# Attention value product regrouped: hi and lo probabilities streamed under one stationary load, halves summed afterwards, new semaphores up to the output projection

A Trainium2 kernel in raw Bass, reviewed for correctness before it was run.

## The reference

~~~python
import math
import jax, jax.numpy as jnp
from jax import lax
import numpy as np
D_MODEL = 2048
BATCH = 1
SEQ = 256
DEPTH = 2
D_MIX = D_MODEL
D_POOL = D_MIX // 2
POOL_WINDOWS = (2, 4, 8, 16)
N_POOL_GROUPS = len(POOL_WINDOWS)
POOL_C = D_POOL // N_POOL_GROUPS
N_HEADS = 8
NOPE_DIM = 128
ROPE_DIM = 64
V_DIM = 128
D_ATT = N_HEADS * V_DIM
Q_LORA = D_MODEL // 4
KV_LORA = D_MODEL // 4
ROPE_THETA = 10000.0
Q_BLOCK = 128
D_IN = D_POOL + Q_LORA + KV_LORA + ROPE_DIM
D_FF = 5632
CONV_W = 3
PLE_DIM = 256
EPS = 1e-6
kernel_name = 'hybrid_pool_mla_convffn_ple'
def rms_norm(x, g):
    xf = x.astype(jnp.float32)
    y = xf * lax.rsqrt(jnp.mean(xf * xf, axis=-1, keepdims=True) + EPS)
    return (y * g.astype(jnp.float32)).astype(x.dtype)
def rope_tables(positions):
    inv_freq = 1.0 / (ROPE_THETA ** (jnp.arange(0, ROPE_DIM, 2, dtype=jnp.float32) / ROPE_DIM))
    ang = positions.astype(jnp.float32)[..., None] * inv_freq
    return jnp.cos(ang), jnp.sin(ang)
def apply_rope(x, cos, sin):
    half = x.shape[-1] // 2
    xf = x.astype(jnp.float32)
    x1, x2 = xf[..., :half], xf[..., half:]
    return jnp.concatenate([x1 * cos - x2 * sin, x2 * cos + x1 * sin], axis=-1).astype(x.dtype)
def multiscale_pool(u, pool_w, pool_scale):
    B, S, _ = u.shape
    uf = u.astype(jnp.float32)
    cs = jnp.cumsum(uf, axis=1)
    t = jnp.arange(S)
    outs = []
    for g, w in enumerate(POOL_WINDOWS):
        c = cs[..., g * POOL_C:(g + 1) * POOL_C]
        lag = jnp.pad(c, ((0, 0), (w, 0), (0, 0)))[:, :S]
        cnt = jnp.minimum(t + 1, w).astype(jnp.float32)[None, :, None]
        outs.append((c - lag) / cnt)
    pooled = jnp.stack(outs, axis=2)
    diff = (pooled - uf.reshape(B, S, N_POOL_GROUPS, POOL_C)).astype(u.dtype)
    y = jnp.einsum('bsgc,gcd->bsgd', diff, pool_w).reshape(B, S, D_POOL)
    return y * pool_scale
def latent_attention(c_q, c_kv, k_rope_raw, cos, sin, q_norm_g, w_uq, kv_norm_g, w_ukv):
    B, S, _ = c_q.shape
    q = (rms_norm(c_q, q_norm_g) @ w_uq).reshape(B, S, N_HEADS, NOPE_DIM + ROPE_DIM)
    q_nope = q[..., :NOPE_DIM]
    q_rope = apply_rope(q[..., NOPE_DIM:], cos[:, :, None], sin[:, :, None])
    kv = (rms_norm(c_kv, kv_norm_g) @ w_ukv).reshape(B, S, N_HEADS, NOPE_DIM + V_DIM)
    k_nope, v = kv[..., :NOPE_DIM], kv[..., NOPE_DIM:]
    k_rope = apply_rope(k_rope_raw, cos, sin)
    scale = 1.0 / math.sqrt(NOPE_DIM + ROPE_DIM)
    nb = S // Q_BLOCK
    qn = q_nope.reshape(B, nb, Q_BLOCK, N_HEADS, NOPE_DIM).transpose(1, 0, 2, 3, 4)
    qr = q_rope.reshape(B, nb, Q_BLOCK, N_HEADS, ROPE_DIM).transpose(1, 0, 2, 3, 4)
    k_pos = jnp.arange(S)
    def block(args):
        qn_b, qr_b, bi = args
        s = (jnp.einsum('bqhd,bkhd->bhqk', qn_b, k_nope).astype(jnp.float32)
             + jnp.einsum('bqhr,bkr->bhqk', qr_b, k_rope).astype(jnp.float32)) * scale
        q_pos = bi * Q_BLOCK + jnp.arange(Q_BLOCK)
        s = jnp.where(q_pos[:, None] >= k_pos[None, :], s, -jnp.inf)
        pr = jax.nn.softmax(s, axis=-1).astype(v.dtype)
        return jnp.einsum('bhqk,bkhd->bqhd', pr, v)
    out = lax.map(block, (qn, qr, jnp.arange(nb)))
    return out.transpose(1, 0, 2, 3, 4).reshape(B, S, D_ATT)
def causal_depthwise_conv(x, w, b):
    C = x.shape[-1]
    y = lax.conv_general_dilated(x, w[:, None, :].astype(x.dtype), window_strides=(1,),
                                 padding=[(CONV_W - 1, 0)],
                                 dimension_numbers=('NWC', 'WIO', 'NWC'),
                                 feature_group_count=C)
    return y + b
def conv_gated_ffn(x, w_up, conv_w, conv_b, w_down):
    gu = x @ w_up
    gate, up = gu[..., :D_FF], gu[..., D_FF:]
    gate = causal_depthwise_conv(gate, conv_w, conv_b)
    return (jax.nn.silu(gate) * up) @ w_down
def setup_inputs(seed: int = 0) -> dict:
    key = jax.random.key(seed)
    ks = jax.random.split(key, 24)
    f32 = jnp.float32
    def nrm(k, shape, fan_in):
        return jax.random.normal(k, shape, f32) * (fan_in ** -0.5)
    def gain(k, shape):
        return 1.0 + 0.02 * jax.random.normal(k, shape, f32)
    return {
        'x': jax.random.normal(ks[0], (BATCH, SEQ, D_MODEL), f32),
        'p': jax.random.normal(ks[1], (DEPTH, BATCH, SEQ, PLE_DIM), f32),
        'positions': jnp.broadcast_to(jnp.arange(SEQ, dtype=jnp.int32), (BATCH, SEQ)),
        'norm_mix_g': gain(ks[2], (DEPTH, D_MODEL)),
        'w_in': nrm(ks[3], (DEPTH, D_MODEL, D_IN), D_MODEL),
        'pool_w': nrm(ks[4], (DEPTH, N_POOL_GROUPS, POOL_C, POOL_C), POOL_C),
        'pool_scale': gain(ks[5], (DEPTH, D_POOL)),
        'q_norm_g': gain(ks[6], (DEPTH, Q_LORA)),
        'w_uq': nrm(ks[7], (DEPTH, Q_LORA, N_HEADS * (NOPE_DIM + ROPE_DIM)), Q_LORA),
        'kv_norm_g': gain(ks[8], (DEPTH, KV_LORA)),
        'w_ukv': nrm(ks[9], (DEPTH, KV_LORA, N_HEADS * (NOPE_DIM + V_DIM)), KV_LORA),
        'w_out': nrm(ks[10], (DEPTH, D_MIX, D_MODEL), D_MIX),
        'norm_ffn_g': gain(ks[11], (DEPTH, D_MODEL)),
        'w_up': nrm(ks[12], (DEPTH, D_MODEL, 2 * D_FF), D_MODEL),
        'conv_w': nrm(ks[13], (DEPTH, CONV_W, D_FF), CONV_W),
        'conv_b': 0.01 * jax.random.normal(ks[14], (DEPTH, D_FF), f32),
        'w_down': nrm(ks[15], (DEPTH, D_FF, D_MODEL), D_FF),
        'norm_ple_g': gain(ks[16], (DEPTH, D_MODEL)),
        'w_ple': nrm(ks[17], (DEPTH, PLE_DIM, D_MODEL), PLE_DIM),
        'w_ple_gate': nrm(ks[18], (DEPTH, D_MODEL, D_MODEL), D_MODEL),
        'final_norm_g': gain(ks[19], (D_MODEL,)),
    }
def reference(x, p, positions, norm_mix_g, w_in, pool_w, pool_scale, q_norm_g, w_uq,
              kv_norm_g, w_ukv, w_out, norm_ffn_g, w_up, conv_w, conv_b, w_down,
              norm_ple_g, w_ple, w_ple_gate, final_norm_g):
    cos, sin = rope_tables(positions)
    o1 = D_POOL
    o2 = o1 + Q_LORA
    o3 = o2 + KV_LORA
    h = x
    for i in range(DEPTH):
        u = rms_norm(h, norm_mix_g[i]) @ w_in[i]
        y_pool = multiscale_pool(u[..., :o1], pool_w[i], pool_scale[i])
        y_att = latent_attention(u[..., o1:o2], u[..., o2:o3], u[..., o3:], cos, sin,
                                 q_norm_g[i], w_uq[i], kv_norm_g[i], w_ukv[i])
        h = h + jnp.concatenate([y_pool, y_att], axis=-1) @ w_out[i]
        h = h + conv_gated_ffn(rms_norm(h, norm_ffn_g[i]), w_up[i], conv_w[i], conv_b[i], w_down[i])
        gate = jax.nn.sigmoid(rms_norm(h, norm_ple_g[i]) @ w_ple_gate[i])
        h = h + (p[i] @ w_ple[i]) * gate
    return rms_norm(h, final_norm_g)
_drawn_inputs = setup_inputs
def setup_inputs(seed=0):
    import zlib
    import numpy as np
    out = dict(_drawn_inputs(seed))
    spreads = {}
    factors = {'norm_mix_g': 3.844,
     'pool_scale': 3.944,
     'q_norm_g': 8.0,
     'kv_norm_g': 8.0,
     'norm_ffn_g': 3.499,
     'conv_b': 8.0,
     'norm_ple_g': 8.0,
     'final_norm_g': 2.917}
    for name, (base, spread) in spreads.items():
        noise = np.random.default_rng([zlib.crc32(name.encode()), seed]).standard_normal(out[name].shape)
        drawn = base * np.exp(spread * noise) if base else spread * noise
        out[name] = __import__('jax').numpy.asarray(drawn.astype(out[name].dtype))
    for name, factor in factors.items():
        out[name] = (out[name] * factor).astype(out[name].dtype)
    return out
~~~

## The kernel before

This version passed the check below.

Parts that the change does not touch are left out, as marked.

~~~python
from contextlib import ExitStack
import numpy as np
import concourse.bass as bass
from concourse import mybir
P = 128
F32 = mybir.dt.float32
F32R = mybir.dt.float32r
I32 = mybir.dt.int32
ACT = mybir.ActivationFunctionType
ALU = mybir.AluOpType
POOL_WINDOWS = (2, 4, 8, 16)
HEADS, NOPE, ROPE, VDIM = 8, 128, 64, 128
THETA = 10000.0
EPS = 1e-6
MASKED = -3.0e38
CHUNK = 2048
HALF = CHUNK // 2
RAW_SLOTS = 4
HALF_SLOTS = 6
AHEAD = 4
PAD = max(POOL_WINDOWS)
DVE_REDUCED = 18
BLK = 512
LATE = (6, 6, 4)
T_BANKS = 4
ACC_UNIT = 4
JOB_UNIT = 8
ROWS_JOBS = 5
P_JOBS = 4
WARM = 14
WARM_MORE = 5
# ... lines 32 to 88 left out
def build(nc, x, p, positions, norm_mix_g, w_in, pool_w, pool_scale, q_norm_g, w_uq, kv_norm_g, w_ukv,
          w_out, norm_ffn_g, w_up, conv_w, conv_b, w_down, norm_ple_g, w_ple, w_ple_gate, final_norm_g, out):
    L, D, _ = w_in.shape
    S = x.shape[1]
    D_FF = w_down.shape[1]
    D_POOL = pool_scale.shape[1]
    LORA = w_uq.shape[1]
    PLE = w_ple.shape[1]
    TT = S // P
    plan = layer_plan(D, D_FF)
    N_BLK, UNITS, KT = plan["n_blk"], plan["units"], plan["kt"]
    CH, BL, JB = plan["chunk"], plan["block"], plan["job"]
    CHUNKS, BLOCKS, JOBS = plan["chunks"], plan["blocks"], plan["jobs"]
    LKT = LORA // P
    PKT = D_POOL // P
    UNIT_CHUNKS = 3 * (KT // 4)
    UNIT_HALVES = 2 * UNIT_CHUNKS
    SCALE = float(NOPE + ROPE) ** -0.5
    LW = (LORA + ROPE) // 2
    KVR = LORA - LW
# ... lines 109 to 112 left out
    JS, JT, JY = head_jobs(JB["heads"])
    LAST = plan["last"]
    FFN_JOBS = JB["p"] - JB["ffn"]
    POOL_JOBS = 4
    TURNS = JOBS - POOL_JOBS - (ROWS_JOBS - 1) - FFN_JOBS - (P_JOBS - 1)
# ... lines 118 to 123 left out
    G_MIX, G_FFN, G_PLE = 0, KT, 2 * KT
    POOL_S = 3 * KT
    FKT = D_FF // P
    TAP = [POOL_S + PKT + t * FKT for t in range(3)]
    BIAS = TAP[2] + FKT
    G_Q = BIAS + FKT
    G_KV = G_Q + LKT
    N_PRM = G_KV + LKT
    ROWS_G = 3 * KT + PKT
    with ExitStack() as ctx:
        def sb(name, shape, dt=F32, scope=ctx):
            return scope.enter_context(nc.sbuf_tensor(name, shape, dt))
        def sem(name):
            return ctx.enter_context(nc.semaphore(name))
# ... lines 138 to 168 left out
        C_D, C_LORA, C_EPS, C_POWER, C_HALF = range(5)
# ... lines 170 to 181 left out
            red = sb("red", [P, 2, TT, ROPE // 2], scope=scope)
            table_word = sb("table_word", [P, 1], scope=scope)
        with ExitStack() as scope:
            with ExitStack() as early:
                lat = sb("lat", [P, 2, TT, BLK], scope=early)
                kr_tok = sb("kr_tok", [P, TT, P], scope=early)
                kr_in = sb("kr_in", [P, TT, ROPE], scope=early)
                kr_tmp = sb("kr_tmp", [P, 2, TT, ROPE // 2], scope=early)
                sq_lat = sb("sq_lat", [P, TT, BLK], scope=early)
            with ExitStack() as early:
                qr_tok = sb("qr_tok", [P, TT, BLK], scope=early)
                qr_tmp = sb("qr_tmp", [P, 2, BLK // 2], scope=early)
            v = (sb("v_hi", [P, TT, HEADS * VDIM], F32R, scope=scope),
                 sb("v_lo", [P, TT, HEADS * VDIM], F32R, scope=scope))
            q_both = sb("q_both", [P, HEADS // 2, 2, S], F32R, scope=scope)
            with ExitStack() as early:
                u_pool = [sb(f"u_pool{i}", [P, 4, PAD + S], scope=early) for i in range(2)]
            prob = sb("prob", [P, 2, 3 * P], scope=scope)
            pt = (sb("pt_hi", [P, 3 * P], F32R, scope=scope), sb("pt_lo", [P, 3 * P], F32R, scope=scope))
        with ExitStack() as scope:
            gate_f = sb("gate_f", [P, 4, S], scope=scope)
            up_f = sb("up_f", [P, 4, S], scope=scope)
            conv = sb("conv", [P, 4, S], scope=scope)
            rstd_row = sb("rstd_row", [P, S], scope=scope)
            sb("below_p", [P, 3, S], scope=scope)
            gt = (sb("gt_hi", [P, 4, S], F32R, scope=scope), sb("gt_lo", [P, 4, S], F32R, scope=scope))
            p_tok = sb("p_tok", [P, TT, PLE], scope=scope)
            ppt = (sb("ppt_hi", [P, 2, S], F32R, scope=scope), sb("ppt_lo", [P, 2, S], F32R, scope=scope))
            sq_h = sb("sq_h", [P, TT, BLK], mybir.dt.bfloat16, scope=scope)
        with ExitStack() as scope:
            pw = sb("pw", [P, 2, TT, 2 * BLK], scope=scope)
            sg = sb("sg", [P, 2, TT, BLK], scope=scope)
        acc = [ctx.enter_context(nc.psum_tensor(f"acc{i}", [P, 2, BLK], F32)) for i in range(2)]
        tps = ctx.enter_context(nc.psum_tensor("tps", [P, T_BANKS, BLK], F32))
        raw_landed = [sem(f"raw_landed{i}") for i in range(RAW_SLOTS)]
        first_landed = sem("first_landed")
        quarter_landed = sem("quarter_landed")
# ... lines 219 to 227 left out
        acc_free = [sem(f"acc_free{i}") for i in range(2)]
        t_ready = sem("t_ready")
        t_done = sem("t_done")
        x_landed = [sem(f"x_landed{i}") for i in range(N_BLK)]
        mix_landed = sem("mix_landed")
# ... lines 233 to 251 left out
        lat_hi = sem("lat_hi")
        kr_out = sem("kr_out")
        kr_step = sem("kr_step")
        kr_hi = sem("kr_hi")
        u_lo = sem("u_lo")
        win_step = sem("win_step")
        diff_done = sem("diff_done")
        diff_hi = sem("diff_hi")
        diff_lo = sem("diff_lo")
        qr_step = sem("qr_step")
        qr_hi = sem("qr_hi")
        qk_hi = sem("qk_hi")
        v_hi = sem("v_hi")
        ypool_hi = sem("ypool_hi")
        s_ready = sem("s_ready")
        e_done = sem("e_done")
        p_rec = sem("p_rec")
        p_norm = sem("p_norm")
        s_sum = sem("s_sum")
        pt_hi = sem("pt_hi")
        y_hi = sem("y_hi")
        rows_wide = sem("rows_wide")
        rows_done = sem("rows_done")
        gate_step = sem("gate_step")
        up_done = sem("up_done")
        gate_lo = sem("gate_lo")
        up_lo = sem("up_lo")
        conv_step = sem("conv_step")
        silu_done = sem("silu_done")
        conv_done = sem("conv_done")
        tanh_done = sem("tanh_done")
        g_done = sem("g_done")
        g_hi = sem("g_hi")
        g_lo = sem("g_lo")
        p_hi = sem("p_hi")
        ple_step = sem("ple_step")
        fin_done = sem("fin_done")
# ... lines 289 to 294 left out
        LAT_Q, LAT_KV = 0, LKT
        DIFF = 2 * LKT
        Q_T, K_T = 0, HEADS
        HJ = KT // 2
        SQ = N_BLK - 1
        STEPS = 4 + 2 + 2 + 4 + 5
        WIN_STEPS = 1 + 2 * (2 + 1) + sum(w.bit_length() for w in POOL_WINDOWS)
# ... lines 302 to 321 left out
        def _(sp):
# ... lines 323 to 344 left out
            def load_rows():
                for i, g in ((1, norm_ffn_g), (2, norm_ple_g)):
                    sp.dma_start(rows_g[KT * i:KT * (i + 1)], g.rearrange("l (k p) -> k l p", p=P)).then_inc(
                        rows_landed, 16)
                sp.dma_start(rows_g[POOL_S:POOL_S + PKT], pool_scale.rearrange("l (k p) -> k l p", p=P)).then_inc(
                    rows_landed, 16)
            def rows(w, l, k0, nk, cols, n):
# ... lines 352 to 440 left out
        def _(pool):
# ... lines 442 to 470 left out
            for c0, g in ((G_Q, q_norm_g), (G_KV, kv_norm_g)):
                pool.dma_start(prm_all[:, 0:L, c0:c0 + LKT], g.rearrange("l (p k) -> p l k", k=LKT)).then_inc(
                    lat_landed, 16)
            def factor(done, src, dst, n_terms, step0, halved=False):
                k = 0
                pool.wait_ge(rstd_done, done + 1)
# ... lines 477 to 536 left out
        def _(act):
# ... lines 538 to 541 left out
            def split(l, m):
# ... lines 543 to 551 left out
                at, n = span(m)
                copy(w_hi[:, half_of(m), 0:n], raw[:, c % RAW_SLOTS, at:at + n], ACT.Copy).then_inc(hi_done, 1)
            def steps(l, a, b):
                for m in range(a, b):
# ... lines 556 to 558 left out
            def gained(l, job, dst, kt, gain, done):
                act.wait_ge(t_ready, turned(l, job))
                for i in range(2):
                    ins = copy(dst[0][:, kt + i, :], tps[:, job % T_BANKS, i * S:(i + 1) * S], ACT.Copy,
# ... lines 563 to 567 left out
            act.wait_ge(w_used, 1)
            copy(w_hi[:, 0, 0:BLK], raw[:, 0, 0:BLK], ACT.Copy).then_inc(quarter_hi, 1)
            act.wait_ge(prm_ready, 1)
            mix_job(0, 0)
            act.wait_ge(first_landed, 16)
            copy(w_hi[:, 0, BLK:HALF], raw[:, 0, BLK:HALF], ACT.Copy).then_inc(hi_done, 1)
            split(0, 1)
            for i in range(1, 4):
# ... lines 576 to 603 left out
            def whole(l, b, bank, dst, done):
                copy(dst, acc[b % 2][:, bank, :], ACT.Copy).then_inc(done, 1)
            for l in range(L):
                if l > 0:
# ... lines 608 to 668 left out
                steps(l, 20, 26)
                act.wait_ge(t_ready, turned(l, JB["kr"]))
                bank = tps[:, JB["kr"] % T_BANKS, 0:S]
                copy(k_hi[:, :], bank, ACT.Copy).then_inc(kr_hi, 1)
                for i in range(2):
                    gained(l, JB["ckv"] + i, xb, LAT_KV + 2 * i, G_KV + 2 * i, lat_hi)
                steps(l, 26, 28)
                def pooled(i):
                    u = u_pool[i][:, :, PAD:PAD + S]
                    if i == 0:
                        for k in range(2):
                            b = BL["pool"] + k
                            block_ready(act, l, b)
                            copy(u[:, 2 * k:2 * k + 2, :], acc[b % 2][:, :, S:2 * S], ACT.Copy).then_inc(u_lo, 1)
                    else:
                        halves_used(act, l, 2 * CH["pool"] + 15)
                        copy(u[:, 0:3, :], tps[:, 1:4, S:2 * S], ACT.Copy).then_inc(u_lo, 1)
                        copy(u[:, 3, :], tps[:, 0, S:2 * S], ACT.Copy).then_inc(u_lo, 1)
                def diffs(i, k):
                    act.wait_ge(diff_done, 4 * l + 2 * i + k + 1)
                    kt = DIFF + 4 * i + 2 * k
                    copy(xb[0][:, kt:kt + 2, :], u_pool[i][:, 2 * k:2 * k + 2, PAD:PAD + S], ACT.Copy).then_inc(
                        diff_hi, 1)
                pooled(0)
# ... lines 693 to 698 left out
                def qk(b, kt, number=None):
# ... lines 700 to 703 left out
                    for k in range(2):
                        copy(xa[0][:, kt + 2 * k:kt + 2 * k + 2, :], acc[b % 2][:, k, :].rearrange(
                            "p (a b) -> p a b", b=S), ACT.Copy).then_inc(qk_hi, 1)
                qk(BL["qnope"], Q_T, 1)
                steps(l, 40, 42)
# ... lines 709 to 713 left out
                for i in range(2):
                    job = JB["qrope"] + i
                    act.wait_ge(t_ready, turned(l, job))
                    pair = tps[:, job % T_BANKS, :].rearrange("p (a b) -> p a b", b=S)
                    copy(q_both[0:ROPE, 2 * i:2 * i + 2, 0, :], pair[0:ROPE], ACT.Copy)
                    copy(q_both[ROPE:P, 2 * i:2 * i + 2, 1, :], pair[ROPE:P], ACT.Copy).then_inc(qr_hi, 1)
                def value(i):
                    b = BL["v"] + i
# ... lines 722 to 729 left out
                value(0)
                steps(l, 46, 48)
                value(1)
                steps(l, 48, 50)
                def pool_rows(n):
                    b = BL["poolw"] + n
                    block_ready(act, l, b)
                    for k in range(4):
                        kt = 4 * n + k
                        copy(xb[0][:, kt, :], acc[b % 2][:, k // 2, (k % 2) * S:(k % 2 + 1) * S], ACT.Copy,
                             scale=scalar_of(POOL_S + kt)).then_inc(ypool_hi, 1)
                for i in range(HEADS + 2):
                    if i == 0:
                        pool_rows(0)
                    if i == HEADS + 1:
                        steps(l, 49 + i, 50 + i)
                    if i >= 2:
                        act.wait_ge(t_ready, turned(l, JY[i - 2]))
                        copy(xb[0][:, PKT + i - 2, :], tps[:, JY[i - 2] % T_BANKS, 0:S], ACT.Copy).then_inc(y_hi, 1)
                    if 1 <= i <= HEADS:
                        act.wait_ge(t_ready, turned(l, JT[i - 1]))
                        copy(pt[0][:, :], tps[:, JT[i - 1] % T_BANKS, 0:3 * P], ACT.Copy).then_inc(pt_hi, 1)
                    if i < HEADS:
                        act.wait_ge(s_ready, HEADS * l + i + 1)
                        copy(prob[:, i % 2, 0:P], prob[:, i % 2, 0:P], ACT.Exp, bias=nmx[:, i % 2, 0:1],
                             scale=SCALE, accum_out=psums[:, i % 2, 0:1])
                        copy(prob[:, i % 2, P:3 * P], prob[:, i % 2, P:3 * P], ACT.Exp, bias=nmx[:, i % 2, 1:2],
                             scale=SCALE, accum_out=psums[:, i % 2, 1:2]).then_inc(e_done, 1)
                    if i == 1:
                        pool_rows(1)
                        steps(l, 50, 51)
                    elif 1 < i <= HEADS:
                        steps(l, 49 + i, 50 + i)
                def norm_job(job0, i, dst, gain):
                    gained(l, job0 + i, dst, 2 * i, gain + 2 * i, hT_hi)
                def out_job(j):
                    for i in (2 * j, 2 * j + 1):
                        norm_job(JB["ffn_norm"], i, xa, G_FFN)
                steps(l, 59, 66)
                squares(l, 0, 1)
                out_job(0)
                steps(l, 66, 70)
                squares(l, 1, 2)
                out_job(1)
                steps(l, 70, 78)
                squares(l, 2, 3)
                out_job(2)
# ... lines 777 to 779 left out
                def split_u(l, v, m):
# ... lines 781 to 785 left out
                    copy(w_hi[:, half_of(m), :], raw[:, c % RAW_SLOTS, (m % 2) * HALF:(m % 2 + 1) * HALF],
                         ACT.Copy).then_inc(hi_done, 1)
                def unit(l, u, v, with_down):
                    m0 = 2 * CH["ffn"] + (16 if with_down else 0)
# ... lines 790 to 793 left out
                    if with_down:
                        go(0, 2)
                        halves_used(act, l, m0 - 1, v)
                        act.wait_ge(g_done, UNITS * l + u)
                        copy(gt[0][:, :, :], conv[:, :, :], ACT.Copy).then_inc(g_hi, 1)
                    go(2, 9)
                    for k in range(2):
                        block_ready(act, l, b0 + k, v)
                        copy(gate_f[:, 2 * k:2 * k + 2, :], acc[k][:, :, S:2 * S], ACT.Copy).then_inc(gate_lo, 1)
                    go(9, 13)
                    act.wait_ge(conv_done, UNITS * l + u + 1)
# ... lines 805 to 807 left out
                    act.wait_ge(g_done, UNITS * l + u)
                    copy(up_f[:, :, :], tps[:, :, S:2 * S], ACT.Copy).then_inc(up_lo, 1)
                    if with_down:
                        go(17, 24)
# ... lines 812 to 814 left out
                act.wait_ge(g_done, UNITS * l + UNITS)
                copy(xa[0][:, 0:4, :], conv[:, :, :], ACT.Copy).then_inc(g_hi, 1)
                d0 = 2 * (CHUNKS - plan["n_blk"] * 4 - 2 - N_BLK)
                def ple_job(j):
                    for i in (2 * j, 2 * j + 1):
                        norm_job(JB["ple_norm"], i, xb, G_PLE)
                steps(l, d0, d0 + 1)
                act.wait_ge(t_ready, turned(l, JB["p"]))
                copy(ppt[0][:, :, :].rearrange("p a b -> p (a b)"), tps[:, JB["p"] % T_BANKS, :], ACT.Copy).then_inc(
                    p_hi, 1)
                steps(l, d0 + 1, d0 + 3)
                e0 = d0 + 2 * N_BLK
                def pw_out(i):
                    for k in range(2):
# ... lines 829 to 833 left out
                        for t in range(TT):
                            copy(pw[:, i, t, k * BLK:(k + 1) * BLK], acc[b % 2][:, t, :], ACT.Copy).then_inc(
                                acc_free[b % 2], 1)
                def gate_tanh(j):
# ... lines 838 to 882 left out
            def scale_rows(t):
                act.wait_ge(rstd_done, 5 * L + 2 + t)
                act.wait_ge(fin_gained, 2)
                copy(h_g[:, t, 0:2 * BLK], h_g[:, t, 0:2 * BLK], ACT.Copy, scale=rstd["final"][:, t:t + 1]).then_inc(
                    fin_wide, 1)
            last_tanh(L - 1, 0)
# ... lines 889 to 899 left out
        def _(dve):
# ... lines 901 to 938 left out
            def gained(l, job, dst, kt, gain, hi_sem, value):
                dve.wait_ge(hi_sem, value)
                for i in range(2):
                    ins = lo(dst[1][:, kt + i, :], tps[:, job % T_BANKS, i * S:(i + 1) * S], dst[0][:, kt + i, :],
                             scalar_of(gain + i))
                ins.then_inc(t_done, 1)
            def mix_job(l, i):
                gained(l, JB["mix"] + i, xa, 2 * i, G_MIX + 2 * i, hT_hi, 3 * HJ * l + i + 1)
# ... lines 947 to 992 left out
            for l in range(L):
# ... lines 994 to 1046 left out
                bank = tps[:, JB["kr"] % T_BANKS, 0:S]
                dve.tensor_copy(mix_row[:, :], tps[:, JB["kr"] % T_BANKS, S:2 * S]).then_inc(win_step, 1)
                lo(k_lo[0:ROPE, 0, :], bank[0:ROPE], k_hi[0:ROPE, :])
                lo(k_lo[ROPE:P, 1, :], bank[ROPE:P], k_hi[ROPE:P, :]).then_inc(t_done, 1)
                for i in range(2):
                    gained(l, JB["ckv"] + i, xb, LAT_KV + 2 * i, G_KV + 2 * i, lat_hi, 4 * l + 3 + i)
# ... lines 1053 to 1154 left out
                for i in range(2):
                    job = JB["qrope"] + i
                    dve.wait_ge(qr_hi, 2 * l + i + 1)
                    two = lambda x: x[:, 2 * i:2 * i + 2, :].rearrange("p a b -> p (a b)")
                    pair = tps[:, job % T_BANKS, :].rearrange("p (a b) -> p a b", b=S)
                    heads = q_both[:, 2 * i:2 * i + 2, :, :]
                    lo(heads[ROPE:P, :, 0, :], pair[0:ROPE], heads[0:ROPE, :, 0, :])
                    lo(heads[0:ROPE, :, 1, :], pair[ROPE:P], heads[ROPE:P, :, 1, :]).then_inc(t_done, 1)
                def value(i):
                    b = BL["v"] + i
                    for t in range(TT):
                        dve.wait_ge(v_hi, 4 * l + 2 * i + t + 1)
                        lo(v[1][:, t, i * BLK:(i + 1) * BLK], acc[b % 2][:, t, :],
                           v[0][:, t, i * BLK:(i + 1) * BLK]).then_inc(acc_free[b % 2], 1)
                value(0)
                steps(l, 46, 47)
                diffs(1, 0)
                diffs(1, 1)
                steps(l, 47, 48)
                value(1)
                def pool_rows(n):
                    b = BL["poolw"] + n
                    for i in range(4):
                        kt = 4 * n + i
                        if i % 2 == 0:
                            dve.wait_ge(ypool_hi, PKT * l + kt + 2)
                        ins = lo(xb[1][:, kt, :], acc[b % 2][:, i // 2, (i % 2) * S:(i % 2 + 1) * S],
                                 xb[0][:, kt, :], scalar_of(POOL_S + kt))
                        if i % 2:
                            ins.then_inc(acc_free[b % 2], 1)
                for i in range(HEADS + 2):
                    k = i % 2
                    if i < HEADS:
                        bank = tps[:, JS[i] % T_BANKS]
                        dve.wait_ge(t_ready, turned(l, JS[i]))
                        dve.sem_inc(scores_seen, 1)
                        dve.tensor_tensor(prob[:, k, 0:P], bank[:, P:2 * P], mask[:, P:2 * P], ALU.add).then_inc(
                            s_sum, 1)
                        dve.tensor_tensor_reduce(prob[:, k, P:3 * P], bank[:, 2 * P:4 * P], mask[:, :], 1.0, MASKED,
                                                 ALU.add, ALU.max, mx[:, k, 1:2])
                        dve.wait_ge(s_sum, HEADS * l + i + 1)
                        dve.tensor_tensor_reduce(prob[:, k, 0:P], bank[:, 0:P], prob[:, k, 0:P], 1.0, MASKED,
                                                 ALU.add, ALU.max, mx[:, k, 0:1]).then_inc(t_done, 1)
                        dve.wait_ge(t_done, JOBS * l + JS[i] + 1 + T_BANKS)
                        dve.tensor_scalar(nmx[:, k, :], mx[:, k, :], -SCALE, None, ALU.mult).then_inc(s_ready, 1)
                    if i == 0:
                        steps(l, 48, 49)
                        pool_rows(0)
                    if i == HEADS + 1:
                        steps(l, 49 + i, 50 + i)
                    if i >= 2:
                        dve.wait_ge(y_hi, HEADS * l + i - 1)
                        lo(xb[1][:, PKT + i - 2, :], tps[:, JY[i - 2] % T_BANKS, 0:S],
                           xb[0][:, PKT + i - 2, :]).then_inc(t_done, 1)
                    if 1 <= i <= HEADS:
                        dve.wait_ge(pt_hi, HEADS * l + i)
                        lo(pt[1][:, :], tps[:, JT[i - 1] % T_BANKS, 0:3 * P], pt[0][:, :]).then_inc(t_done, 1)
                    if i < HEADS:
                        dve.wait_ge(e_done, HEADS * l + i + 1)
                        dve.reciprocal(prec[:, k, :], psums[:, k, :]).then_inc(p_rec, 1)
                        dve.wait_ge(p_rec, HEADS * l + i + 1)
                        dve.tensor_scalar(prob[:, k, 0:P], prob[:, k, 0:P], prec[:, k, 0:1], None, ALU.mult)
                        dve.tensor_scalar(prob[:, k, P:3 * P], prob[:, k, P:3 * P], prec[:, k, 1:2], None,
                                          ALU.mult).then_inc(p_norm, 1)
                    if i == 0:
                        steps(l, 49, 50)
                    elif i == 1:
                        pool_rows(1)
                        steps(l, 50, 51)
                    elif i <= HEADS:
                        steps(l, 49 + i, 50 + i)
                def add_block(l, b, j, v, finished):
                    block_ready(dve, l, b, v)
                    for t in range(TT):
                        hb = h[:, t, j * BLK:(j + 1) * BLK]
                        dve.tensor_tensor(hb, acc[b % 2][:, t, :], hb, ALU.add).then_inc(acc_free[b % 2], 1)
                    if finished:
                        dve.wait_ge(acc_free[b % 2], BLOCKS * l + 2 * (b // 2 + 2))
                        dve.sem_inc(h_ready, 1)
                def out_job(j):
                    for i in (2 * j, 2 * j + 1):
                        gained(l, JB["ffn_norm"] + i, xa, 2 * i, G_FFN + 2 * i, hT_hi, 3 * HJ * l + HJ + i + 1)
                steps(l, 59, 64)
                add_block(l, BL["out"], 0, None, True)
                steps(l, 64, 66)
                out_job(0)
                steps(l, 66, 68)
                add_block(l, BL["out"] + 1, 1, None, True)
                steps(l, 68, 70)
                out_job(1)
# ... lines 1245 to 1252 left out
                def unit(l, u, vv, with_down):
# ... lines 1254 to 1267 left out
                    def rows_kept():
                        dve.wait_ge(t_ready, turned(l, JB["rows"]))
                        dve.tensor_copy(rstd_row[:, :], tps[:, JB["rows"] % T_BANKS, 0:S]).then_inc(t_done, ROWS_JOBS)
                        dve.wait_ge(t_done, JOBS * l + (JB["ffn"] + T_BANKS))
                        dve.sem_inc(rows_done, 1)
                    def by_row(x):
# ... lines 1274 to 1318 left out
                    def gated():
                        dve.wait_ge(up_lo, UNITS * l + u + 1)
                        dve.tensor_tensor(up_f[:, :, :], tps[:, :, 0:S], up_f[:, :, :], ALU.add).then_inc(up_done, 1)
                        dve.wait_ge(up_done, UNITS * l + u + 1)
                        dve.sem_inc(t_done, 4)
# ... lines 1324 to 1326 left out
                    def add_down(j):
# ... lines 1328 to 1331 left out
                        for t in range(TT):
                            hb = h[:, t, j * BLK:(j + 1) * BLK]
                            dve.tensor_tensor(hb, tps[:, 2 * (j - 2) + t, :], hb, ALU.add).then_inc(t_done, 1)
                    if with_down:
                        go(16, 17)
# ... lines 1337 to 1358 left out
                two = lambda x: x[:, :, :].rearrange("p a b -> p (a b)")
                lo(two(ppt[1]), tps[:, JB["p"] % T_BANKS, :], two(ppt[0])).then_inc(t_done, P_JOBS)
                steps(l, d0 + 1, d0 + 2)
                for j in range(N_BLK):
# ... lines 1363 to 1441 left out
        def _(pe):
# ... lines 1443 to 1449 left out
            pe.transpose(acc[1][:, 0, 0:KT], rows_g[0:KT, 0, :], ident[0:KT, 0:KT]).then_inc(prm_t, 1)
            def three(dst, a_hi, a_lo, b_hi, b_lo, first, last):
                pe.matmul(dst, a_hi, b_hi, start=first, stop=False)
                pe.matmul(dst, a_lo, b_hi, start=False, stop=False)
# ... lines 1454 to 1478 left out
            def new_job(l, job, v=None):
                pe.wait_ge(t_done, JOBS * l + (job + 1) if v is None else JOBS * l + JOB_UNIT * v + (job + 1))
                return tps[:, job % T_BANKS]
            def jobs_split(l, job):
                pe.wait_ge(t_done, JOBS * l + (job + 1 + T_BANKS))
            def block_split(l, b, v=None):
                if v is None:
# ... lines 1486 to 1488 left out
            def turn(l, job, tiles, v=None):
                bank = new_job(l, job, v)
                for t in range(TT):
                    for i in range(2):
                        ins = pe.transpose(bank[:, i * S + t * P:i * S + (t + 1) * P], tiles(t, i), ident[:, :])
                ins.then_inc(t_ready, 1)
            def turn_h(l, job0, i):
                turn(l, job0 + i, lambda t, k: h[:, t, (2 * i + k) * P:(2 * i + k + 1) * P])
# ... lines 1497 to 1542 left out
            for l in range(L):
# ... lines 1544 to 1661 left out
                for t in range(TT):
                    ins = pe.transpose(bank[:, S + t * P:S + (t + 1) * P], u_pool[1][:, t, PAD:PAD + P], ident[:, :])
                ins.then_inc(t_ready, 1)
                turn_lat(1, JB["ckv"])
                by_rows(m, left_bank, 6, 8)
# ... lines 1667 to 1709 left out
                for n in range(2):
                    free_acc(l, b + n)
                    for k in range(LKT):
# ... lines 1713 to 1716 left out
                        for t in range(TT):
                            tok = slice(t * P, (t + 1) * P)
                            ins = three(acc[(b + n) % 2][:, t, :], xb[0][:, LAT_KV + k, tok],
                                        xb[1][:, LAT_KV + k, tok], hi[:, cols], lo[:, cols], k == 0, k == LKT - 1)
                        if n == 1:
# ... lines 1722 to 1724 left out
                def scores(i):
                    bank = new_job(l, JS[i]) if i > 0 else tps[:, JS[0] % T_BANKS]
                    q_hi, q_lo = xa[0][:, Q_T + i, 0:P], xa[1][:, Q_T + i, 0:P]
                    parts = bank[:, 0:2 * P].rearrange("p (a b) -> p a b", b=P)
                    pe.matmul(parts, q_hi, x_both[:, K_T + i, :, 0:P], start=True, stop=False)
                    pe.matmul(bank[:, 0:P], q_lo, xa[0][:, K_T + i, 0:P], start=False, stop=False)
                    odd = i % 2
                    pe.matmul(parts, q_both[:, i // 2, odd, 0:P], k_all[:, 0:2 + odd:1 + odd, 0:P], start=False,
                              stop=True)
                    dst = bank[:, 2 * P:4 * P]
                    three(dst, xa[0][:, Q_T + i, P:S], xa[1][:, Q_T + i, P:S], xa[0][:, K_T + i, :],
                          xa[1][:, K_T + i, :], True, False)
                    pe.matmul(dst, q_both[:, i // 2, odd, P:S], k_hi[:, :], start=False, stop=False)
                    ins = pe.matmul(dst, q_both[:, i // 2, odd, P:S], k_lo[:, odd, :], start=False, stop=True)
                    ins.then_inc(t_ready, 1)
                def outputs(i):
                    assert JT[i] >= JY[i] - T_BANKS
                    jobs_split(l, JT[i])
                    bank = tps[:, JY[i] % T_BANKS]
                    f = slice(i * VDIM, (i + 1) * VDIM)
                    three(bank[:, 0:S], v[0][:, 0, f], v[1][:, 0, f], pt[0][:, 0:S], pt[1][:, 0:S], True, False)
                    three(bank[:, P:S], v[0][:, 1, f], v[1][:, 1, f], pt[0][:, S:3 * P], pt[1][:, S:3 * P],
                          False, True).then_inc(t_ready, 1)
                def probs(i):
                    pe.wait_ge(p_norm, HEADS * l + i + 1)
                    bank = new_job(l, JT[i])
                    for n in range(3):
                        ins = pe.transpose(bank[:, n * P:(n + 1) * P], prob[:, i % 2, n * P:(n + 1) * P],
                                           ident[:, :])
                    ins.then_inc(t_ready, 1)
                def pool_out(i):
                    b = BL["poolw"] + i
                    hi, lo = halves(l, 2 * CH["poolw"] + i)
                    free_acc(l, b)
                    for g in range(2):
                        for n in range(2):
                            dst = acc[b % 2][:, g, n * S:(n + 1) * S]
                            for k in range(2):
                                cols = slice((2 * g + k) * S + n * P, (2 * g + k) * S + (n + 1) * P)
                                d = DIFF + 4 * i + 2 * g + k
                                ins = three(dst, hi[:, cols], lo[:, cols], xb[0][:, d, :], xb[1][:, d, :], k == 0,
                                            k == 1)
                    ins.then_inc(w_used, 1)
                jobs_split(l, JB["qrope"] + 1)
                m_out, b_out = 2 * CH["out"], BL["out"]
                for i in range(HEADS + 2):
                    if i < HEADS:
                        scores(i)
                    if 2 <= i <= HEADS:
                        outputs(i - 2)
                    if 1 <= i <= HEADS:
                        probs(i - 1)
                    if i == 0:
                        pe.wait_ge(diff_lo, 4 * l + 4)
                        pool_out(0)
                        pool_out(1)
                    elif i <= HEADS:
                        j, k = (i - 1) // 4, (i - 1) % 4
                        if j == 0 and k == 2:
                            block_split(l, BL["poolw"] + 1)
                        square_half(l, m_out + i - 1, b_out + j, xb, 2 * k, k == 0, False)
                m_out += HEADS
                for j in range(2):
                    for k in range(4):
                        if j == 0 and k in (0, 3):
                            jobs_split(l, JY[HEADS - 3 if k == 0 else HEADS - 1])
                        square_half(l, m_out, b_out + j, xb, 8 + 2 * k, False, k == 3)
                        m_out += 1
                        if j == 0 and k == 0:
                            outputs(HEADS - 1)
                        if j == 1 and k == 1:
                            pe.wait_ge(h_ready, 3 * N_BLK * l + N_BLK + 1)
                            turn_h(l, JB["ffn_norm"], 0)
                            turn_h(l, JB["ffn_norm"], 1)
                square_halves(l, m_out, b_out + 2, xb, 0, 2)
                pe.wait_ge(h_ready, 3 * N_BLK * l + N_BLK + 2)
                turn_h(l, JB["ffn_norm"], 2)
                turn_h(l, JB["ffn_norm"], 3)
                square_halves(l, m_out, b_out + 2, xb, 2, 8)
                m_out += 8
                square_halves(l, m_out, b_out + 3, xb, 0, 2)
                pe.wait_ge(h_ready, 3 * N_BLK * l + N_BLK + 3)
                turn_h(l, JB["ffn_norm"], 4)
                turn_h(l, JB["ffn_norm"], 5)
                square_halves(l, m_out, b_out + 3, xb, 2, 8)
                def down(m, b, g, v=None, job=None):
                    for i in range(2):
                        hi, lo = halves(l, m + i, v)
                        if i == 0 and job is None:
                            free_acc(l, b, v)
                        for k in range(2):
# ... lines 1816 to 1829 left out
                def unit(u, v, with_down):
# ... lines 1831 to 1841 left out
                    else:
# ... lines 1843 to 1849 left out
                        for t in range(TT):
                            ins = pe.transpose(bank[:, t * P:(t + 1) * P], up_f[:, t, 0:P], ident[:, :])
                        ins.then_inc(t_ready, 1)
                        jobs_split(l, JB["ffn_norm"] + 7)
                        by_rows(m0, gate_bank, 6, 8, v)
# ... lines 1855 to 1930 left out
_INS = ['x', 'p', 'positions', 'norm_mix_g', 'w_in', 'pool_w', 'pool_scale', 'q_norm_g', 'w_uq', 'kv_norm_g',
        'w_ukv', 'w_out', 'norm_ffn_g', 'w_up', 'conv_w', 'conv_b', 'w_down', 'norm_ple_g', 'w_ple',
        'w_ple_gate', 'final_norm_g']
def kernel(**inputs):
# ... lines 1935 to 1938 left out
    for name in _INS:
        a = np.ascontiguousarray(inputs[name])
        arrays[f"in_{name}"] = a
        args.append(nc.dram_tensor(f"in_{name}", a.shape, mybir.dt.from_np(a.dtype), kind="ExternalInput").ap())
    out = nc.dram_tensor("out_0", arrays["in_x"].shape, F32, kind="ExternalOutput").ap()
# ... lines 1944 to 1947 left out
~~~

## The change

The probability-times-value product for each head is cut from six matmuls to four. The hi and lo parts of the transposed probabilities now sit side by side in `pt_both`, so one pass with `v_hi` stationary fills both halves of a PSUM bank, and the `v_lo` terms are added to the first half. ScalarE copies the second half into `y_part`, VectorE adds the two halves into a double-buffered `y_f`, and the hi/lo split of the head output reads `y_f` instead of PSUM. The PSUM job is handed back after the sum, and the output projection waits per pair of heads on a new semaphore `y_done`.

~~~diff
--- before.py
+++ after.py
@@ -196,9 +196,12 @@
             q_both = sb("q_both", [P, HEADS // 2, 2, S], F32R, scope=scope)
             with ExitStack() as early:
                 u_pool = [sb(f"u_pool{i}", [P, 4, PAD + S], scope=early) for i in range(2)]
             prob = sb("prob", [P, 2, 3 * P], scope=scope)
-            pt = (sb("pt_hi", [P, 3 * P], F32R, scope=scope), sb("pt_lo", [P, 3 * P], F32R, scope=scope))
+            pt_both = sb("pt", [P, 2, 3 * P], F32R, scope=scope)
+            pt = (pt_both[:, 0, :], pt_both[:, 1, :])
+            y_part = sb("y_part", [P, S], scope=scope)
+            y_f = sb("y_f", [P, 2, S], scope=scope)
         with ExitStack() as scope:
             gate_f = sb("gate_f", [P, 4, S], scope=scope)
             up_f = sb("up_f", [P, 4, S], scope=scope)
             conv = sb("conv", [P, 4, S], scope=scope)
@@ -266,8 +269,11 @@
         s_ready = sem("s_ready")
         e_done = sem("e_done")
         p_rec = sem("p_rec")
         p_norm = sem("p_norm")
+        y_copied = sem("y_copied")
+        y_sum = sem("y_sum")
+        y_done = sem("y_done")
         s_sum = sem("s_sum")
         pt_hi = sem("pt_hi")
         y_hi = sem("y_hi")
         rows_wide = sem("rows_wide")
@@ -744,9 +750,11 @@
                     if i == HEADS + 1:
                         steps(l, 49 + i, 50 + i)
                     if i >= 2:
                         act.wait_ge(t_ready, turned(l, JY[i - 2]))
-                        copy(xb[0][:, PKT + i - 2, :], tps[:, JY[i - 2] % T_BANKS, 0:S], ACT.Copy).then_inc(y_hi, 1)
+                        if l + i > 2:
+                            act.wait_ge(y_sum, HEADS * l + i - 2)
+                        copy(y_part[:, :], tps[:, JY[i - 2] % T_BANKS, S:2 * S], ACT.Copy).then_inc(y_copied, 1)
                     if 1 <= i <= HEADS:
                         act.wait_ge(t_ready, turned(l, JT[i - 1]))
                         copy(pt[0][:, :], tps[:, JT[i - 1] % T_BANKS, 0:3 * P], ACT.Copy).then_inc(pt_hi, 1)
                     if i < HEADS:
@@ -754,8 +762,11 @@
                         copy(prob[:, i % 2, 0:P], prob[:, i % 2, 0:P], ACT.Exp, bias=nmx[:, i % 2, 0:1],
                              scale=SCALE, accum_out=psums[:, i % 2, 0:1])
                         copy(prob[:, i % 2, P:3 * P], prob[:, i % 2, P:3 * P], ACT.Exp, bias=nmx[:, i % 2, 1:2],
                              scale=SCALE, accum_out=psums[:, i % 2, 1:2]).then_inc(e_done, 1)
+                    if i >= 2:
+                        act.wait_ge(y_sum, HEADS * l + i - 1)
+                        copy(xb[0][:, PKT + i - 2, :], y_f[:, i % 2, :], ACT.Copy).then_inc(y_hi, 1)
                     if i == 1:
                         pool_rows(1)
                         steps(l, 50, 51)
                     elif 1 < i <= HEADS:
@@ -1181,8 +1192,11 @@
                         ins = lo(xb[1][:, kt, :], acc[b % 2][:, i // 2, (i % 2) * S:(i % 2 + 1) * S],
                                  xb[0][:, kt, :], scalar_of(POOL_S + kt))
                         if i % 2:
                             ins.then_inc(acc_free[b % 2], 1)
+                def y_low(i):
+                    dve.wait_ge(y_hi, HEADS * l + i + 1)
+                    lo(xb[1][:, PKT + i, :], y_f[:, i % 2, :], xb[0][:, PKT + i, :]).then_inc(y_done, 1)
                 for i in range(HEADS + 2):
                     k = i % 2
                     if i < HEADS:
                         bank = tps[:, JS[i] % T_BANKS]
@@ -1202,14 +1216,19 @@
                         pool_rows(0)
                     if i == HEADS + 1:
                         steps(l, 49 + i, 50 + i)
                     if i >= 2:
-                        dve.wait_ge(y_hi, HEADS * l + i - 1)
-                        lo(xb[1][:, PKT + i - 2, :], tps[:, JY[i - 2] % T_BANKS, 0:S],
-                           xb[0][:, PKT + i - 2, :]).then_inc(t_done, 1)
+                        dve.wait_ge(y_copied, HEADS * l + i - 1)
+                        dve.tensor_tensor(y_f[:, k, :], tps[:, JY[i - 2] % T_BANKS, 0:S], y_part[:, :],
+                                          ALU.add).then_inc(y_sum, 1)
+                        dve.sem_inc(t_done, 1)
                     if 1 <= i <= HEADS:
                         dve.wait_ge(pt_hi, HEADS * l + i)
                         lo(pt[1][:, :], tps[:, JT[i - 1] % T_BANKS, 0:3 * P], pt[0][:, :]).then_inc(t_done, 1)
+                    if i >= 3:
+                        y_low(i - 3)
+                    if i == HEADS + 1:
+                        y_low(HEADS - 1)
                     if i < HEADS:
                         dve.wait_ge(e_done, HEADS * l + i + 1)
                         dve.reciprocal(prec[:, k, :], psums[:, k, :]).then_inc(p_rec, 1)
                         dve.wait_ge(p_rec, HEADS * l + i + 1)
@@ -1741,11 +1760,14 @@
                     assert JT[i] >= JY[i] - T_BANKS
                     jobs_split(l, JT[i])
                     bank = tps[:, JY[i] % T_BANKS]
                     f = slice(i * VDIM, (i + 1) * VDIM)
-                    three(bank[:, 0:S], v[0][:, 0, f], v[1][:, 0, f], pt[0][:, 0:S], pt[1][:, 0:S], True, False)
-                    three(bank[:, P:S], v[0][:, 1, f], v[1][:, 1, f], pt[0][:, S:3 * P], pt[1][:, S:3 * P],
-                          False, True).then_inc(t_ready, 1)
+                    parts = bank.rearrange("p (a b) -> p a b", b=S)
+                    pe.matmul(parts, v[0][:, 0, f], pt_both[:, :, 0:S], start=True, stop=False)
+                    pe.matmul(bank[:, 0:S], v[1][:, 0, f], pt[0][:, 0:S], start=False, stop=False)
+                    pe.matmul(parts[:, :, P:S], v[0][:, 1, f], pt_both[:, :, S:3 * P], start=False, stop=False)
+                    pe.matmul(bank[:, P:S], v[1][:, 1, f], pt[0][:, S:3 * P], start=False, stop=True).then_inc(
+                        t_ready, 1)
                 def probs(i):
                     pe.wait_ge(p_norm, HEADS * l + i + 1)
                     bank = new_job(l, JT[i])
                     for n in range(3):
@@ -1785,10 +1807,10 @@
                         square_half(l, m_out + i - 1, b_out + j, xb, 2 * k, k == 0, False)
                 m_out += HEADS
                 for j in range(2):
                     for k in range(4):
-                        if j == 0 and k in (0, 3):
-                            jobs_split(l, JY[HEADS - 3 if k == 0 else HEADS - 1])
+                        if j == 0:
+                            pe.wait_ge(y_done, HEADS * l + 2 * k + 2)
                         square_half(l, m_out, b_out + j, xb, 8 + 2 * k, False, k == 3)
                         m_out += 1
                         if j == 0 and k == 0:
                             outputs(HEADS - 1)
~~~

## The check

The check is the build for the chip, then a run in the instruction-level simulator with its race detector on. The run must end, and the outputs must be finite and agree with the reference within bounds. The ways it can end:

A. it passes
B. a data race: two accesses to the same memory (SBUF, PSUM or DRAM) that nothing orders, a PSUM bank conflict among them
C. a semaphore race: a wait that different increments can meet, or an increment or clear that is not ordered with a wait and can change what the wait sees
D. deadlock or hang: instructions wait on each other for ever, whether the build finds the cycle, the simulator stops, or the run times out
E. NaN or inf turns up in an output or on the way
F. wrong values: finite, but they differ from the reference by more than the check allows
G. a read of memory that was never written or still holds another tile's data, or an access out of bounds
H. the build refuses the kernel: no space, an operand or instruction that the hardware rules do not allow, or a check of the builder such as low-precision accumulation
I. the chip stops the program with an error

## The review, before the run

**Least trusted: `dve.sem_inc(t_done, 1)` right after the add.** Other `sem_inc` calls in view follow a wait on the work they announce, for example `dve.wait_ge(up_done, ...)` before `dve.sem_inc(t_done, 4)`. This one has no such wait. The Trainium skill's PSUM page says a sequencer-side increment can fire while the preceding engine instruction is still running. So `t_done` may announce a free bank while `tensor_tensor` still reads it.

Who can use that early count? The order of PE issue and of DVE increments gives these jobs, relative to the first: S0=0, S1=1, T0=2, S2=3, Y0=4, T1=5, S3=6, Y1=7, T2=8, and so on to S7=18, Y5=19, T6=20, Y6=21, T7=22, Y7=23. With four banks:
- Y0..Y4 are followed in their banks by T2..T6. `probs(i+2)` first runs `pe.wait_ge(p_norm, ...)`. That `p_norm` comes from a DVE instruction later in the same iteration as the add for Y_i, and DVE completes in order. The read is finished.
- Y5 is followed by Y7, which waits for T7's DVE `lo`, one iteration later.
- Y6 and Y7 are followed by later jobs (the `ffn_norm` turns), behind `h_ready`. That follows the output projection, hence all of `y_done`.

Every next writer is therefore ordered by a second path.

**Order of increments on `t_done`.** For i<8, DVE has already waited for S(i)'s increment. For i=8 and 9, `y_copied` implies `outputs`, whose `jobs_split(l, JT[i])` implies the previous T increment. T's own increment is issued after the `sem_inc`. The counter stays totally ordered, one increment per job.

**`y_part`, single buffer.** ACT rewrites it after `y_sum >= 8l+i-2`, the previous head's add. The guard `l + i > 2` skips only the very first use; l=1, i=2 waits for 8.

**`y_f`, two slots.** Head h uses h%2 in all three places. The add for head i-2 overwrites head i-4, whose `y_low` ran in iteration i-1 after waiting `y_hi`. ACT's and DVE's reads are both finished.

**PSUM bank.** ACT reads columns S:2S after `t_ready`. DVE reads 0:S after `y_copied`. The engines never meet in the bank.

**Projection input.** Step k reads rows 8+2k and 9+2k, heads 2k and 2k+1; `y_done >= 8l+2k+2` covers both. `y_low` runs for heads 0..6 at i=3..9, plus head 7 at i=9: eight increments per layer. Rows 8..15 held `DIFF`; `pool_out` precedes Y0 on PE.

**`pt`.** ACT still waits for Y(i-2) before writing T(i-1).

**Deadlock.** In iteration i, ACT waits for `y_sum` of head i-2 only after `exp`. DVE needs just S(i) and `y_copied` for that add. `y_low(i-3)` needs a `y_hi` from ACT's previous iteration. PE's `y_done >= 2` before `outputs(7)` was met by DVE iteration 4. Half 62 is split at the start of i=9. There is no cycle.

**Matmuls.** `start=True` covers all 512 columns, so later accumulations land on set bits in both halves. k-tile 1 adds only at P:S, matching the causal layout of `pt`. The terms equal hi·hi + lo·hi + hi·lo. Columns without a final `stop` were already read before the change. Shapes [P,2,256] and [P,2,128] agree on both sides.

**SBUF overlay.** From the scope start, `pt` still ends at 30720; `y_part` is 30720–31744 and `y_f` 31744–33792. They overlap `u_pool1` (28928–33280), finished through `diff_lo`, and `sq_h` (30720–32768). The shown `squares` calls follow the head loop and need the updated `h`, which DVE produces after the last `y_low`. Peak grows 512 bytes past `u_pool1`; total room is not visible. Three more semaphores look harmless.

**Numerics.** One extra fp32 add, no change of scale.

A 0.82, B 0.06, C 0.03, D 0.02, E 0.005, F 0.02, G 0.01, H 0.03, I 0.005.

Forecast: A

## The result

The version failed with a data race.

~~~text
RaceCondition: Single-core race (core 0)
WRITE(y_f) without proper synchronization with prior op READ(y_f) which is DVE instruction #281, but this WRITE is only synchronized with DVE instructions through #280.
Prior Instruction I-3412 : DVE TensorTensor wait:S[y_hi]>=6 out=[dt.float32r@xb_lo_set+3328:[[4096, 128], [1, 256]]] in=[dt.float32@y_f_set+256:[[512, 128], [1, 256]], dt.float32@xb_hi_set+3328:[[4096, 128], [1, 256]]] op=AluOpType.subtract  update:S[y_done]++1
Current Instruction I-3420 : DVE TensorTensor wait:S[y_copied]>=8 out=[dt.float32@y_f_set+256:[[512, 128], [1, 256]]] in=[dt.float32@tps_set+1024:[[2048, 128], [1, 256]], dt.float32@y_part_set:[[256, 128], [1, 256]]] op=AluOpType.add  update:S[y_sum]++1
~~~

## The repair

A later version passed the same check. Against the failing version:

~~~diff
--- before.py
+++ after.py
@@ -265,19 +265,18 @@
         qr_hi = sem("qr_hi")
         qk_hi = sem("qk_hi")
         v_hi = sem("v_hi")
         ypool_hi = sem("ypool_hi")
         s_ready = sem("s_ready")
         e_done = sem("e_done")
         p_rec = sem("p_rec")
         p_norm = sem("p_norm")
         y_copied = sem("y_copied")
-        y_sum = sem("y_sum")
         y_done = sem("y_done")
         s_sum = sem("s_sum")
         pt_hi = sem("pt_hi")
         y_hi = sem("y_hi")
         rows_wide = sem("rows_wide")
         rows_done = sem("rows_done")
         gate_step = sem("gate_step")
         up_done = sem("up_done")
         gate_lo = sem("gate_lo")
@@ -745,32 +744,34 @@
                         copy(xb[0][:, kt, :], acc[b % 2][:, k // 2, (k % 2) * S:(k % 2 + 1) * S], ACT.Copy,
                              scale=scalar_of(POOL_S + kt)).then_inc(ypool_hi, 1)
                 for i in range(HEADS + 2):
                     if i == 0:
                         pool_rows(0)
                     if i == HEADS + 1:
                         steps(l, 49 + i, 50 + i)
                     if i >= 2:
                         act.wait_ge(t_ready, turned(l, JY[i - 2]))
-                        if l + i > 2:
-                            act.wait_ge(y_sum, HEADS * l + i - 2)
+                        if i > 2:
+                            act.wait_ge(t_done, JOBS * l + JY[i - 3] + 1 + T_BANKS)
+                        elif l > 0:
+                            act.wait_ge(t_done, JOBS * (l - 1) + JY[HEADS - 1] + 1 + T_BANKS)
                         copy(y_part[:, :], tps[:, JY[i - 2] % T_BANKS, S:2 * S], ACT.Copy).then_inc(y_copied, 1)
                     if 1 <= i <= HEADS:
                         act.wait_ge(t_ready, turned(l, JT[i - 1]))
                         copy(pt[0][:, :], tps[:, JT[i - 1] % T_BANKS, 0:3 * P], ACT.Copy).then_inc(pt_hi, 1)
                     if i < HEADS:
                         act.wait_ge(s_ready, HEADS * l + i + 1)
                         copy(prob[:, i % 2, 0:P], prob[:, i % 2, 0:P], ACT.Exp, bias=nmx[:, i % 2, 0:1],
                              scale=SCALE, accum_out=psums[:, i % 2, 0:1])
                         copy(prob[:, i % 2, P:3 * P], prob[:, i % 2, P:3 * P], ACT.Exp, bias=nmx[:, i % 2, 1:2],
                              scale=SCALE, accum_out=psums[:, i % 2, 1:2]).then_inc(e_done, 1)
                     if i >= 2:
-                        act.wait_ge(y_sum, HEADS * l + i - 1)
+                        act.wait_ge(t_done, JOBS * l + JY[i - 2] + 1 + T_BANKS)
                         copy(xb[0][:, PKT + i - 2, :], y_f[:, i % 2, :], ACT.Copy).then_inc(y_hi, 1)
                     if i == 1:
                         pool_rows(1)
                         steps(l, 50, 51)
                     elif 1 < i <= HEADS:
                         steps(l, 49 + i, 50 + i)
                 def norm_job(job0, i, dst, gain):
                     gained(l, job0 + i, dst, 2 * i, gain + 2 * i, hT_hi)
                 def out_job(j):
@@ -1212,21 +1213,22 @@
                         dve.wait_ge(t_done, JOBS * l + JS[i] + 1 + T_BANKS)
                         dve.tensor_scalar(nmx[:, k, :], mx[:, k, :], -SCALE, None, ALU.mult).then_inc(s_ready, 1)
                     if i == 0:
                         steps(l, 48, 49)
                         pool_rows(0)
                     if i == HEADS + 1:
                         steps(l, 49 + i, 50 + i)
                     if i >= 2:
                         dve.wait_ge(y_copied, HEADS * l + i - 1)
+                        if l + i > 3:
+                            dve.wait_ge(y_done, HEADS * l + i - 3)
                         dve.tensor_tensor(y_f[:, k, :], tps[:, JY[i - 2] % T_BANKS, 0:S], y_part[:, :],
-                                          ALU.add).then_inc(y_sum, 1)
-                        dve.sem_inc(t_done, 1)
+                                          ALU.add).then_inc(t_done, 1)
                     if 1 <= i <= HEADS:
                         dve.wait_ge(pt_hi, HEADS * l + i)
                         lo(pt[1][:, :], tps[:, JT[i - 1] % T_BANKS, 0:3 * P], pt[0][:, :]).then_inc(t_done, 1)
                     if i >= 3:
                         y_low(i - 3)
                     if i == HEADS + 1:
                         y_low(HEADS - 1)
                     if i < HEADS:
                         dve.wait_ge(e_done, HEADS * l + i + 1)
~~~

## Which parts matter

Each of these was run through the same check:

- only the part of the repair at lines 754 to 755 (from `if l + i > 2:`) of the failing version: failed with a data race, as before
- only the part of the repair at lines 767 to 767 (from `act.wait_ge(y_sum, HEADS * l + i - 1)`) of the failing version: failed with a data race ("RaceCondition: Single-core race (core 0) / READ(y_f) without proper synchronization with prior op WRITE(y_f) which is DVE instruction #208, but this READ is only synchronized with DVE instructions through #207. / Prior Instruction I-3279 : DVE TensorTensor wait:S[y_copied]>=1 out=[dt.float32@y_f_set:[[512, 128], [1, 256]]] in=[dt.float32@tps_set+1536:[[2048, 128], [1, 256]], dt.float32@y_part_set:[[256, 128], [1, 256]]] op=AluOpType.add  update:S[y_sum]++1")
- only the part of the repair at lines 1221 to 1223 (from `dve.tensor_tensor(y_f[:, k, :], tps[:, JY[i - 2] % T_BANKS, 0:S], y_pa`) of the failing version: deadlocked ("DeadlockException: Deadlock detected! / simulate(): machine quiescent with 14 timeline(s) still parked — deadlock: /   core 0 I-1270: parked on SemWait { wait: SyncWait { sync_type: semaphore, id: 162, ant_name: Some("y_sum"), wait_mode: sem_ge_imm, wait_value: Some(1), wait_reg: None }, receive_overhead_ns: 8 }")
- the repair without its part at lines 274 to 274 (from `y_sum = sem("y_sum")`) of the failing version: passed the check

## Why

The fault is a write after a read on `y_f` with both accesses on VectorE. It appears only in the last trip of the head loop.

The tool's two instructions can be placed from their waits. The prior read waits `y_hi>=6`. In `y_low` that is `HEADS * l + i + 1` with l=0 and head 5, so it reads slot 1 and runs in trip i=8 as `y_low(i - 3)`. The write waits `y_copied>=8`, which is `HEADS * l + i - 1` with l=0 and i=9. It is the add for head 7, again into slot 1.

What the write knows of VectorE comes through `y_copied`:
- ScalarE's copy for head 7 waits `y_sum >= 7`, the add of trip 8.
- It also waits `t_ready` from `outputs(7)`, which waits `jobs_split(l, JT[7])`, the `lo(pt[1]...)` of trip 8.
- PE's `y_done` wait before `outputs(7)` asks only for 2.

In trip 8 the VectorE order is the add, then `lo(pt[1]...)`, then `y_low(5)`. By the waits shown, the newest known instruction is therefore the `lo`, directly in front of `y_low(5)`. The waits inside `steps` and `square_half` are left out, but "through #280" against #281 says that they add nothing newer.

Earlier trips escape because `y_low` is followed by `dve.reciprocal(...)` and `dve.wait_ge(p_rec, ...)` under `if i < HEADS`. That self-wait covers every earlier VectorE instruction. The reader of trip 7 is still covered; the reader of trip 8 is the first with no `p_rec` wait behind it.

By that reading, the lines of the repair that remove the race are, joined here:

`if l + i > 3: dve.wait_ge(y_done, HEADS * l + i - 3)`

Head h's `y_low` brings `y_done` to 8l+h+1. The add at trip i overwrites head i-4, which needs 8l+i-3. At i=9 that is 6, exactly the increment of `y_low(5)`. This is a real ordering and not a silencing. At l=1, i=2 the guard skips the wait. There the `p_rec` waits of trips 0 and 1 of the same layer already stand between the old reader and the add, and the full repair passed.

The rest of the repair replaces `y_sum` by `t_done`, now attached to the add itself.
- The change at 754 to 755 alone failed as before. `t_done` for head 6 is still raised in trip 8 in front of `y_low(5)`, so it says nothing of that read.
- The change at 767 alone failed earlier, at the first head. With the old separate `dve.sem_inc(t_done, 1)`, reaching the `t_done` count does not show that the add finished, so ScalarE's read of `y_f` was unordered with #208.
- The part at 1221 to 1223 contains the `y_done` wait but also drops the `y_sum` increment. In ScalarE's code order the first wait for `y_sum` at 1 is the one before its read of `y_f` at l=0, i=2. The add that used to raise it no longer does, so the wait is never met.
- Deleting the `y_sum` declaration is tidying: the repair without it passed.

The smallest repair the evidence supports is the `y_done` wait alone, inserted before the add with `y_sum` and `sem_inc` kept. This was not run. Whether the checker would then object later to the separate `sem_inc` is not settled, because the failing run stopped in layer 0.

## On a chip

No run or skill page shows harm on a chip from this case. The Trainium skill's VectorE page measures stale data for an unwaited read after a write on that engine, while here a later write follows an earlier read in the same in-order queue. What lies between the two in `steps` is left out, so harm is neither shown nor excluded.

## The review in hindsight

The step that went wrong: "The add for head i-2 overwrites head i-4, whose `y_low` ran in iteration i-1 after waiting `y_hi`. ACT's and DVE's reads are both finished." It took program order on VectorE for completion. The `y_hi` wait shows that ScalarE's read is done, but nothing shown there says that `y_low` itself has finished.

The code gave the warning. The kernel waits on VectorE's own semaphores, for example `dve.wait_ge(p_rec, ...)` and `dve.wait_ge(s_sum, ...)`. Asking which such wait follows `y_low` gives `p_rec` for trips up to 7 and none in the shown lines of trips 8 and 9. The chain behind `y_copied` at trip 9 ends at `lo(pt[1]...)`, one instruction short. The review traced `y_f` with a general i and did not work the last two trips separately.

Its suspicion of `dve.sem_inc(t_done, 1)` was sound as to meaning: the run of line 767 alone shows that this increment does not stand for the add. It was not the reported fault.

## What to carry to other kernels

When a buffer is reused by VectorE, name the wait or explicit drain that shows the earlier access has finished; program order did not satisfy this race detector. Check the drain trips of a software-pipelined loop on their own, because a self-wait that covers the steady trips by accident may sit under a condition that is false at the end. When a release moves to a separate `sem_inc` with no wait on the instruction in front of it and no explicit drain between them, do not treat it as completion of that instruction.
